# A change to a kernel

A Trainium2 kernel in Tile. Each change is traced through the code before it is run; then its result is given, and at the end why.

## The inputs

From the reference program:

~~~python
D_MODEL = 1024
BATCH = 1
SEQ = 256
DEPTH = 1
ATTN_HEADS = 8
ATTN_WIDTH = D_MODEL // 2
ATTN_HEAD_DIM = ATTN_WIDTH // ATTN_HEADS
MLSTM_HEADS = 4
MLSTM_WIDTH = D_MODEL - ATTN_WIDTH
MLSTM_HEAD_DIM = MLSTM_WIDTH // MLSTM_HEADS
IN_COLS = 3 * ATTN_WIDTH + 2 * MLSTM_WIDTH
CONV_WIDTH = 4
MLSTM_CHUNK = 64
MOBA_BLOCK = 256
MOBA_TOPK = 3
MOBA_QCHUNK = 32
D_FF = ((8 * D_MODEL // 3 + 127) // 128) * 128
N_MOD = 9
EPS = 1e-6
kernel_name = 'hymba_moba_mlstm_macaron_adaln'
_first_inputs = setup_inputs
_narrow_inputs = setup_inputs
~~~

The reference program's inputs, by name, type and shape:

~~~text
x: float32 [1, 256, 1024]
c: float32 [1, 1024]
w_ada: float32 [1, 1024, 9216]
b_ada: float32 [1, 9216]
ffn1_norm: float32 [1, 1024]
ffn1_w_gate: float32 [1, 1024, 2816]
ffn1_w_up: float32 [1, 1024, 2816]
ffn1_w_down: float32 [1, 2816, 1024]
mix_norm: float32 [1, 1024]
w_in: float32 [1, 1024, 2560]
conv_w: float32 [1, 4, 512]
conv_b: float32 [1, 512]
w_q_m: float32 [1, 4, 128, 128]
w_k_m: float32 [1, 4, 128, 128]
w_v_m: float32 [1, 4, 128, 128]
w_if: float32 [1, 1536, 8]
b_if: float32 [1, 8]
mlstm_norm: float32 [1, 512]
mlstm_skip: float32 [1, 512]
attn_norm: float32 [1, 512]
w_out: float32 [1, 1024, 1024]
ffn2_norm: float32 [1, 1024]
ffn2_w_gate: float32 [1, 1024, 2816]
ffn2_w_up: float32 [1, 1024, 2816]
ffn2_w_down: float32 [1, 2816, 1024]
final_norm: float32 [1024]
~~~

## The kernel

This version passes the check below.

~~~python
from contextlib import ExitStack
import numpy as np
import concourse.bass as bass
import concourse.tile as tile
from concourse import mybir
from concourse._compat import with_exitstack
from concourse.masks import make_identity
F32 = mybir.dt.float32
F32R = mybir.dt.float32r
BF16 = mybir.dt.bfloat16
AF = mybir.ActivationFunctionType
ALU = mybir.AluOpType
AX = mybir.AxisListType
P = 128
T = 256
D = 1024
ND = 8
NF = 22
NFA = (8, 0, 3)
W = T + 2
NH = 4
AH = 8
EPS = 1e-6
NEG = -1e30
C_BADA = 0
C_N1 = 72
C_N2 = 80
C_N3 = 88
C_NF = 96
C_CW = 104
C_CB = 120
C_MN = 124
C_SK = 128
C_AN = 132
C_BIF = 136
NSM = 137
@with_exitstack
def layer(ctx: ExitStack, tc: tile.TileContext, i, out: bass.AP):
    nc = tc.nc
    act, dve, pool, pe, sp = nc.scalar, nc.vector, nc.gpsimd, nc.tensor, nc.sync
    cst = ctx.enter_context(tc.tile_pool(name="cst", bufs=1))
    wp = ctx.enter_context(tc.tile_pool(name="wp", bufs=1))
    tmp = ctx.enter_context(tc.tile_pool(name="tmp", bufs=3))
    psp = ctx.enter_context(tc.tile_pool(name="psp", bufs=1, space=bass.MemoryType.PSUM))
    cnt = [0]
    def nm(s):
        cnt[0] += 1
        return f"{s}_{cnt[0]}"
    BANKS = {"b": 2, "m": 3, "a": 3}
    def bank(tag):
        return psp.tile([P, 512], F32, tag=tag, name=nm("ps" + tag), bufs=BANKS[tag])
    def t256(tag="t", dt=F32, bufs=2):
        return tmp.tile([P, T], dt, tag=tag, name=nm(tag), bufs=bufs)
    def as32(ap):
        return ap.bitcast(F32)
    def const(shape, dt, name):
        return cst.tile(shape, dt, tag=name, name=name)
    def dma(out, in_):
        return tc.keep_in_program_order(sp.dma_start(out, in_))
    c_row = wp.tile([1, D], F32, tag="ada", name="c_row", bufs=3)
    x_sb = const([P, ND, T], F32, "x")
    sm = const([P, NSM], F32, "sm")
    dma(c_row, i["c"])
    dma(x_sb[:, 0:4], i["x"][:, 0:4])
    dma(x_sb[:, 4:8], i["x"][:, 4:8])
    dma(sm, i["small"])
    eps_t = const([P, 1], F32, "eps")
    dve.memset(eps_t, EPS)
    warm = const([P, 1], F32, "warm")
    act.activation(warm, eps_t, AF.Ln)
    ones_m = const([P, P], F32, "ones_m")
    dve.memset(ones_m, 1.0 / D)
    ones_1 = const([1, P], F32, "ones_1")
    dve.memset(ones_1, 1.0)
    c_bc = const([P, D], F32, "c_bc")
    for k in range(2):
        pc = bank("m")
        pe.matmul(pc, ones_1, c_row[:, k * 512:(k + 1) * 512], start=True, stop=True)
        act.activation(c_bc[:, k * 512:(k + 1) * 512], pc, AF.Copy)
    ident = const([P, P], F32, "ident")
    make_identity(nc, ident)
    ident_b = const([P, P], BF16, "ident_b")
    make_identity(nc, ident_b)
    maskq = const([P, P], BF16, "maskq")
    pool.memset(maskq, 0.0)
    pool.affine_select(out=maskq, in_=maskq, compare_op=ALU.is_ge, fill=NEG, base=0,
                       pattern=[[-1, P]], channel_multiplier=1)
    maskt = const([P, T], F32, "maskt")
    pool.memset(maskt, 0.0)
    pool.affine_select(out=maskt, in_=maskt, compare_op=ALU.is_ge, fill=NEG, base=0,
                       pattern=[[1, T]], channel_multiplier=-1)
    ohc = const([P, NH, NH], F32, "ohc")
    pool.memset(ohc, 0.0)
    for h in range(NH):
        pool.memset(ohc[:, h, h:h + 1], 1.0)
    oh32 = const([36, NH, P], F32, "oh32")
    pool.memset(oh32, 0.0)
    for base in (0, 32):
        pool.affine_select(out=oh32, in_=oh32, compare_op=ALU.not_equal, fill=1.0, base=base,
                           pattern=[[1, NH], [0, P]], channel_multiplier=-1)
    ohr = const([36, NH, P], F32R, "ohr")
    dve.tensor_copy(ohr, oh32)
    SP = 1024
    def load(src):
        n = src.shape[-1]
        raw = wp.tile([P, 2048], F32, tag="raw", name=nm("raw"), bufs=4)
        dma(raw[:, 0:n], src)
        return raw[:, 0:n]
    def split(raw):
        parts = []
        n = raw.shape[-1]
        for b in range(0, n, SP):
            m = min(SP, n - b)
            hi = wp.tile([P, SP], F32R, tag="whi", name=nm("whi"), bufs=5)
            lo = wp.tile([P, SP], F32R, tag="wlo", name=nm("wlo"), bufs=5)
            src = raw[:, b:b + m]
            act.activation(hi[:, 0:m], src, AF.Copy)
            dve.tensor_tensor(lo[:, 0:m], src, as32(hi[:, 0:m]), ALU.subtract)
            parts.append((hi, lo))
        return parts
    def part(w, b0, n):
        hi, lo = w[b0 // SP]
        b0 %= SP
        return hi[:, b0:b0 + n], lo[:, b0:b0 + n]
    def mm3(ps, w, b0, xh, xl, start, stop):
        hi, lo = part(w, b0, P)
        pe.matmul(ps, hi, xh, start=start, stop=False, skip_group_check=True)
        pe.matmul(ps, lo, xh, start=False, stop=False, skip_group_check=True)
        pe.matmul(ps, hi, xl, start=False, stop=stop, skip_group_check=True)
    mod = const([P, 72], F32, "mod")
    b1 = const([P, 72], F32, "b1")
    dve.tensor_scalar(b1, sm[:, 0:72], 1.0, None, ALU.add)
    gs = [const([P, ND], F32, f"gs{k}") for k in range(3)]
    sh = [const([P, ND], F32, f"sh{k}") for k in range(3)]
    gt = [const([P, ND], F32, f"gt{k}") for k in range(3)]
    NCOL = [C_N1, C_N2, C_N3]
    def ada(col, on_pool=False):
        t = wp.tile([P, D], F32, tag="ada", name=nm("ada"), bufs=3)
        dma(t, i["ada"][col])
        if on_pool:
            pr = wp.tile([P, D], F32, tag="prod", name=nm("prod"), bufs=1)
            pool.tensor_tensor(pr, t, c_bc, ALU.mult)
            junk = wp.tile([P, D], BF16, tag="junk2", name=nm("junk"), bufs=1)
            act.activation(junk, pr, AF.Copy, accum_out=mod[:, col:col + 1])
        else:
            junk = wp.tile([P, D], BF16, tag="junk", name=nm("junk"), bufs=1)
            dve.scalar_tensor_tensor(junk, t, 1.0, c_bc, ALU.mult, ALU.mult,
                                     accum_out=mod[:, col:col + 1])
    def ada_norm_fin(k, a, b):
        s0 = 24 * k
        dve.tensor_tensor(sh[k][:, a:b], mod[:, s0 + a:s0 + b], sm[:, s0 + a:s0 + b], ALU.add)
        t = tmp.tile([P, ND], F32, tag="fin", name=nm("fin"), bufs=2)
        dve.tensor_tensor(t[:, a:b], mod[:, s0 + 8 + a:s0 + 8 + b], b1[:, s0 + 8 + a:s0 + 8 + b], ALU.add)
        dve.tensor_tensor(gs[k][:, a:b], t[:, a:b], sm[:, NCOL[k] + a:NCOL[k] + b], ALU.mult)
    def ada_gate_fin(k):
        s0 = 24 * k + 16
        dve.tensor_tensor(gt[k], mod[:, s0:s0 + 8], b1[:, s0:s0 + 8], ALU.add)
        if k != 1:
            dve.tensor_scalar(gt[k], gt[k], 0.5, None, ALU.mult)
    def norm_jobs(k, on_pool=False):
        r = [lambda c=c: ada(24 * k + c, on_pool) for c in range(16)]
        return r + [lambda: ada_norm_fin(k, 0, 8)]
    def gate_jobs(k, on_pool=False):
        r = [lambda c=c: ada(24 * k + 16 + c, on_pool) for c in range(8)]
        return r + [lambda: ada_gate_fin(k)]
    def newton(r0, v, shape, tag):
        q = tmp.tile(shape, F32, tag="nw" + tag, name=nm("nw"), bufs=1)
        dve.scalar_tensor_tensor(q, r0, -0.5, r0, ALU.mult, ALU.mult)
        dve.tensor_tensor(q, q, v, ALU.mult)
        dve.scalar_tensor_tensor(r0, q, 1.5, r0, ALU.add, ALU.mult)
    def rstd_of(parts, scale=1.0, tag="m"):
        ps = bank(tag)[:, 0:T]
        for n, s in enumerate(parts):
            pe.matmul(ps, ones_m, s, start=(n == 0), stop=(n == len(parts) - 1))
        v = t256("rv", bufs=1)
        dve.tensor_scalar(v, ps, scale, EPS, ALU.mult, ALU.add)
        r = t256("rr", bufs=2)
        l = t256("rl", bufs=1)
        act.activation(l, ps, AF.Ln, bias=eps_t, scale=scale)
        act.activation(r, l, AF.Exp, scale=-0.5)
        newton(r, v, [P, T], "x")
        return r
    hh = const([P, ND, W], F32R, "hh")
    hl = const([P, ND, W], F32R, "hl")
    def norm_h(k, d, r):
        t = t256("ht")
        dve.scalar_tensor_tensor(t, x_sb[:, d], gs[k][:, d:d + 1], r, ALU.mult, ALU.mult)
        act.activation(hh[:, d, 0:T], t, AF.Identity, bias=sh[k][:, d:d + 1])
        dve.scalar_tensor_tensor(hl[:, d, 0:T], t, sh[k][:, d:d + 1], as32(hh[:, d, 0:T]), ALU.add, ALU.subtract)
    def pre_h(k, d):
        act.activation(hh[:, d, 0:T], x_sb[:, d], AF.Copy, scale=gs[k][:, d:d + 1])
        dve.scalar_tensor_tensor(hl[:, d, 0:T], x_sb[:, d], gs[k][:, d:d + 1], as32(hh[:, d, 0:T]),
                                 ALU.mult, ALU.subtract)
    def pre_shift(k):
        for c in range(2):
            act.activation(hh[:, :, T + c], sh[k], AF.Copy)
            dve.tensor_tensor(hl[:, :, T + c], sh[k], as32(hh[:, :, T + c]), ALU.subtract)
    def hilo(hi, lo, src):
        act.activation(hi, src, AF.Copy)
        dve.tensor_tensor(lo, src, as32(hi), ALU.subtract)
    acc = const([P, T], F32, "acc")
    def add_sq(d, eng):
        s = t256("sq", bufs=3)
        act.activation(s, x_sb[:, d], AF.Square)
        if d == 0:
            eng.tensor_copy(acc, s)
        elif d < ND - 1:
            eng.tensor_tensor(acc, acc, s, ALU.add)
        return s
    def residual(d, ps, g, k):
        dve.scalar_tensor_tensor(x_sb[:, d], ps, g[:, d:d + 1], x_sb[:, d], ALU.mult, ALU.add)
        if k is None:
            s = add_sq(d, pool)
            pool.tensor_scalar(fin_u[0][:, d], x_sb[:, d], sm[:, C_NF + d:C_NF + d + 1], None, ALU.mult)
            return s
        if d == ND - 1:
            s = add_sq(d, pool)
            pre_h(k, d)
        else:
            pre_h(k, d)
            s = add_sq(d, pool)
        return s
    fin_u = [None]
    def finish(gh, gl, ft, g, u):
        s = t256("sl")
        act.activation(s, g, AF.Silu)
        m = t256("gm")
        dve.tensor_tensor(m, s, u, ALU.mult)
        hilo(gh[:, ft], gl[:, ft], m)
    def finish_pre(gh, gl, ft, g, u, r):
        c = tmp.tile([P, 1], F32, tag="col", name=nm("col"), bufs=3)
        act.activation(c, g[:, T:T + 1], AF.Copy)
        t = t256("ht")
        dve.tensor_tensor(t, r, g[:, 0:T], ALU.mult)
        s = t256("sl")
        act.activation(s, t, AF.Silu, bias=c)
        t2 = t256("ht")
        dve.tensor_tensor(t2, r, u[:, 0:T], ALU.mult)
        m = t256("gm")
        dve.scalar_tensor_tensor(m, t2, u[:, T:T + 1], s, ALU.add, ALU.mult)
        hilo(gh[:, ft], gl[:, ft], m)
    ring = ["b", "m", "a", "b", "m", "a", "m", "a"]
    def ffn(k, src, side, nxt):
        guA, guB, dn = src
        nfa = NFA[k]
        with tc.tile_pool(name=f"g{k}", bufs=1) as gp:
            gh = gp.tile([P, NF, T], F32R, name=f"gh{k}")
            gl = gp.tile([P, NF, T], F32R, name=f"gl{k}")
            if k == 0:
                ps = [bank(t) for t in ring]
                r = r1
                for d in range(ND):
                    for c in (d, 8 + d):
                        ada(c)
                    ada_norm_fin(0, d, d + 1)
                    raw = load(guA[d])
                    norm_h(k, d, r)
                    w = split(raw)
                    for ft in range(nfa):
                        for g in range(2):
                            b0 = (ft * 2 + g) * P
                            mm3(ps[ft][:, g * T:(g + 1) * T], w, b0, hh[:, d, 0:T], hl[:, d, 0:T],
                                start=(d == 0 and g == 0), stop=(d == ND - 1))
                for ft in range(nfa):
                    finish(gh, gl, ft, ps[ft][:, 0:T], ps[ft][:, T:2 * T])
            else:
                ps = [bank(t) for t in ("a", "a", "a", "m", "b", "b")]
                for d in range(ND):
                    if d % 2 == 0:
                        w = split(load(guA[d // 2]))
                    for n in range(6):
                        mm3(ps[n][:, 0:W], w, (d % 2 * 6 + n) * P, hh[:, d], hl[:, d],
                            start=(d == 0), stop=(d == ND - 1))
                r = rstd_of([acc, nxt_sq[0]])
                for d in range(ND):
                    norm_h(k, d, r)
                for ft in range(nfa):
                    finish_pre(gh, gl, ft, ps[2 * ft], ps[2 * ft + 1], r)
            for ft in range(nfa, NF):
                side()
                w = split(load(guB[ft - nfa]))
                pb = bank(ring[ft % 8])
                for d in range(ND):
                    for g in range(2):
                        b0 = (d * 2 + g) * P
                        mm3(pb[:, g * T:(g + 1) * T], w, b0, hh[:, d, 0:T], hl[:, d, 0:T],
                            start=(d == 0 and g == 0), stop=(d == ND - 1))
                finish(gh, gl, ft, pb[:, 0:T], pb[:, T:2 * T])
            if nxt is not None:
                pre_shift(nxt)
            w = None
            for d in range(ND):
                pd = bank(ring[d % 8])
                for ft in range(NF):
                    b = d * NF + ft
                    if b % 16 == 0:
                        side()
                        w = split(load(dn[b // 16]))
                    mm3(pd[:, 0:T], w, (b % 16) * P, gh[:, ft], gl[:, ft],
                        start=(ft == 0), stop=(ft == NF - 1))
                nxt_sq[0] = residual(d, pd[:, 0:T], gt[k], nxt)
    nxt_sq = [None]
    def sider(jobs, n):
        def side():
            for _ in range(n):
                if jobs:
                    jobs.pop(0)()
        return side
    for d in range(ND):
        s = add_sq(d, dve)
    r1 = rstd_of([acc, s])
    jobs = gate_jobs(0) + norm_jobs(1) + gate_jobs(1)
    ffn(0, (i["guA1"], i["guB1"], i["dn1"]), sider(jobs, 2), 1)
    while jobs:
        jobs.pop(0)()
    with tc.tile_pool(name="mix", bufs=1) as mp:
        mixer(tc, nc, i, mp, locals())
    with tc.tile_pool(name="fin", bufs=1) as fp:
        u = fin_u[0] = fp.tile([P, ND, T], F32, name="u_out")
        jobs = gate_jobs(2)
        ffn(2, (i["guA2"], i["guB2"], i["dn2"]), sider(jobs, 1), None)
        r = rstd_of([acc, nxt_sq[0]])
        for d in range(ND):
            (pool if d in (2, 5) else dve).tensor_tensor(u[:, d], u[:, d], r, ALU.mult)
            if d % 2 == 1:
                sp.dma_start(out[:, d - 1:d + 1], u[:, d - 1:d + 1])
def mixer(tc, nc, i, mp, L):
    act, dve, pool, pe, sp = nc.scalar, nc.vector, nc.gpsimd, nc.tensor, nc.sync
    nm, bank, t256, as32, dma = L["nm"], L["bank"], L["t256"], L["as32"], L["dma"]
    load, split, part, mm3, hilo = L["load"], L["split"], L["part"], L["mm3"], L["hilo"]
    sm, hh, hl, tmp, eps_t = L["sm"], L["hh"], L["hl"], L["tmp"], L["eps_t"]
    norm_h, residual, newton, rstd_of = L["norm_h"], L["residual"], L["newton"], L["rstd_of"]
    ident, ident_b, maskq, maskt, ohc, ohr = (L[k] for k in ("ident", "ident_b", "maskq", "maskt", "ohc", "ohr"))
    acc, nxt_sq = L["acc"], L["nxt_sq"]
    def mt(shape, name, dt=F32, tag=None, bufs=1):
        return mp.tile(shape, dt, name=nm(name), tag=tag or name, bufs=bufs)
    raws = [load(i["wxm"][c]) for c in range(2)]
    wT = mt([P, 12, P], "wT", tag="B")
    dma(wT, i["wmT"])
    wv = mt([P, NH, P], "wv")
    dma(wv, i["wv_m"])
    wif = mt([P, 12, 40], "wif")
    dma(wif, i["wif"])
    r = rstd_of([acc, nxt_sq[0]])
    px = [bank(t) for t in ("b", "b", "a", "a")]
    for c in range(2):
        w = split(raws[c])
        for d4 in range(4):
            d = c * 4 + d4
            for h in range(NH):
                mm3(px[h][:, 0:W], w, d4 * 512 + h * P, hh[:, d], hl[:, d], start=(d == 0), stop=(d == 7))
    for d in range(ND):
        norm_h(1, d, r)
    jobs = L["norm_jobs"](2, True)
    def side(n):
        for _ in range(n):
            if jobs:
                jobs.pop(0)()
    pg = bank("m")
    for h in range(NH):
        pe.matmul(pg[:, h * 40:(h + 1) * 40], wT[:, h], wif[:, h * 3], start=(h == 0), stop=False,
                  skip_group_check=True)
        pe.matmul(pg[:, h * 40:(h + 1) * 40], wT[:, 4 + h], wif[:, h * 3 + 1], start=False, stop=True,
                  skip_group_check=True)
        pe.matmul(pg[:, 160 + h * 40:160 + (h + 1) * 40], wT[:, 8 + h], wif[:, h * 3 + 2], start=False,
                  stop=True, skip_group_check=True)
    wg = mt([P, 8, 40], "wg")
    act.activation(wg, pg[:, 0:320], AF.Copy)
    pqk = bank("m")
    for h in range(NH):
        pe.matmul(pqk[:, h * P:(h + 1) * P], wT[:, h], wT[:, 4 + h], start=(h == 0), stop=(h == NH - 1),
                  skip_group_check=True)
    wqk = mt([P, NH, P], "wqk")
    act.activation(wqk, pqk, AF.Copy, scale=float(P) ** -0.5)
    vmean = mt([P, NH], "vmean")
    dve.tensor_reduce(vmean, wv, AX.X, ALU.add)
    dve.tensor_scalar(vmean, vmean, 1.0 / P, None, ALU.mult)
    for h in range(NH):
        dve.tensor_scalar(wv[:, h], wv[:, h], vmean[:, h:h + 1], None, ALU.subtract)
    xm = mt([P, NH, T + 3], "xm", tag="A")
    dve.memset(xm[:, :, 0:3], 0.0)
    xc = mt([P, NH, T], "xc")
    for h in range(NH):
        col = tmp.tile([P, 1], F32, tag="col", name=nm("col"), bufs=3)
        act.activation(col, px[h][:, T:T + 1], AF.Copy)
        t = t256("ht")
        dve.tensor_tensor(t, r, px[h][:, 0:T], ALU.mult)
        act.activation(xm[:, h, 3:T + 3], t, AF.Identity, bias=col)
        cv = t256("gm")
        cw = C_CW + h * 4
        act.activation(cv, xm[:, h, 0:T], AF.Identity, bias=sm[:, C_CB + h:C_CB + h + 1], scale=sm[:, cw:cw + 1])
        for k in range(1, 4):
            dve.scalar_tensor_tensor(cv, xm[:, h, k:k + T], sm[:, cw + k:cw + k + 1], cv, ALU.mult, ALU.add)
        act.activation(xc[:, h], cv, AF.Silu)
    pgt = bank("m")
    for h in range(NH):
        pe.matmul(pgt[0:40, 0:T], wg[:, 4 + h], xm[:, h, 3:T + 3], start=(h == 0), stop=False,
                  skip_group_check=True)
        pe.matmul(pgt[0:40, 0:T], wg[:, h], xc[:, h], start=False, stop=(h == NH - 1), skip_group_check=True)
    gi = mt([NH, T], "gi", tag="R0")
    gf = mt([NH, T], "gf", tag="R1")
    act.activation(gf, pgt[32:36, 0:T], AF.Identity, bias=sm[32:36, C_BIF:C_BIF + 1])
    act.activation(gi, pgt[0:4, 0:T], AF.Identity, bias=sm[0:4, C_BIF:C_BIF + 1])
    ee = mt([NH, T], "ee", tag="R2")
    dve.scalar_tensor_tensor(ee, gf, -1.0, gf, ALU.mult, ALU.min)
    act.activation(ee, ee, AF.Exp)
    u1 = mt([NH, T], "u1", tag="R3")
    dve.tensor_scalar(u1, ee, 1.0, None, ALU.add)
    lg = mt([NH, T], "lg", tag="R4")
    act.activation(lg, u1, AF.Ln)
    dve.scalar_tensor_tensor(u1, u1, -1.0, ee, ALU.add, ALU.subtract)
    dve.tensor_tensor(lg, lg, u1, ALU.subtract)
    dve.scalar_tensor_tensor(gf, gf, 0.0, lg, ALU.min, ALU.subtract)
    F = mt([NH, T], "F", tag="R2")
    dve.tensor_tensor_scan(F, gf, gf, 0.0, ALU.add, ALU.bypass)
    na = mt([NH, T], "na", tag="R3")
    dve.tensor_tensor(na, F, gi, ALU.subtract)
    nM = mt([NH, T], "nM", tag="R4")
    dve.tensor_tensor_scan(nM, na, na, 0.0, ALU.min, ALU.bypass)
    em = mt([NH, T], "em", tag="R1")
    dve.tensor_tensor(em, nM, F, ALU.subtract)
    act.activation(em, em, AF.Exp)
    rows = mt([36, T], "rows", F32R)
    dve.tensor_scalar(rows, maskt[0:36], 0.0, None, ALU.mult)
    def spread(src):
        act.activation(rows[0:4], src, AF.Copy)
        dve.tensor_tensor(rows[32:36], src, as32(rows[0:4]), ALU.subtract)
    pa = bank("m")
    for s in range(2):
        pe.matmul(pa[:, s * 4:s * 4 + 4], na[:, s * P:(s + 1) * P], ident[0:4, 0:4], start=(s == 0), stop=(s == 1),
                  skip_group_check=True)
    nac = mt([P, 8], "nac")
    dve.tensor_copy(nac, pa[:, 0:8])
    spread(nM)
    vm = mt([P, 2, NH, P], "vm")
    for s in range(2):
        pv = bank("m")
        for h in range(NH):
            pe.matmul(pv[:, h * P:(h + 1) * P], xm[:, h, 3 + s * P:3 + (s + 1) * P], wv[:, h],
                      start=(h == 0), stop=(h == NH - 1), skip_group_check=True)
        act.activation(vm[:, s], pv, AF.Copy)
    prow = bank("m")
    cn = mt([P, NH, T], "cn")
    for h in range(NH):
        pq = bank("m")
        pe.matmul(pq[:, 0:T], wqk[:, h], xc[:, h], start=True, stop=False, skip_group_check=True)
        pe.matmul(pq[:, T:2 * T], ohr[:, h], rows, start=False, stop=True, skip_group_check=True)
        qk = t256("qk")
        act.activation(qk, pq[:, 0:T], AF.Copy)
        wE = mt([P, 384], "wE", bufs=2)
        for s in range(2):
            n = T - s * P
            dve.scalar_tensor_tensor(wE[:, s * T:s * T + n], pq[:, T + s * P:2 * T], nac[:, s * 4 + h:s * 4 + h + 1],
                                     maskt[:, 0:n], ALU.subtract, ALU.min)
        act.activation(wE, wE, AF.Exp)
        pS = bank("m")
        pe.matmul(pS[:, 0:T], xc[:, h, 0:P], qk, start=True, stop=False, skip_group_check=True)
        pe.matmul(pS[:, T:384], xc[:, h, P:T], qk[:, P:T], start=False, stop=True, skip_group_check=True)
        dve.tensor_tensor(wE, wE, pS[:, 0:384], ALU.mult)
        pn = bank("m")
        pe.matmul(pn[:, 0:T], vm[:, 0, h], wE[:, 0:T], start=True, stop=False, skip_group_check=True)
        pe.matmul(pn[:, P:T], vm[:, 1, h], wE[:, T:384], start=False, stop=True, skip_group_check=True)
        pe.matmul(prow[0:4, 0:T], ohc[:, h], wE[:, 0:T], start=(h == 0), stop=False, skip_group_check=True)
        pe.matmul(prow[0:4, P:T], ohc[:, h], wE[:, T:384], start=False, stop=(h == NH - 1), skip_group_check=True)
        act.activation(cn[:, h], pn[:, 0:T], AF.Copy)
        s = t256("sq", bufs=3)
        act.activation(s, pn[:, 0:T], AF.Square)
        pe.matmul(prow[0:4, T:2 * T], ohc[:, h], s, start=False, stop=(h == NH - 1), skip_group_check=True)
    dd = mt([NH, T], "dd", tag="R2")
    dve.tensor_copy(dd, prow[0:4, 0:T])
    dve.scalar_tensor_tensor(dd, dd, -1.0, dd, ALU.mult, ALU.max)
    dve.tensor_tensor(dd, dd, em, ALU.max)
    rd = mt([NH, T], "rd", tag="R0")
    dve.reciprocal(rd, dd)
    vv = mt([NH, T], "vv", tag="R2")
    dve.scalar_tensor_tensor(vv, prow[0:4, T:2 * T], 1.0 / P, rd, ALU.mult, ALU.mult)
    dve.tensor_tensor(vv, vv, rd, ALU.mult)
    dve.tensor_scalar(vv, vv, EPS, None, ALU.add)
    rs = mt([NH, T], "rs", tag="R1")
    act.activation(rs, vv, AF.Ln)
    act.activation(rs, rs, AF.Exp, scale=-0.5)
    newton(rs, vv, [NH, T], "r")
    dve.tensor_tensor(rs, rs, rd, ALU.mult)
    spread(rs)
    sc = 64 ** -0.5
    qa = mt([P, 4, T], "qa", tag="B")
    ka = mt([P, 4, T], "ka")
    va = mt([P, 2, 512], "va")
    oa = mt([P, 4, T + 3], "oa", tag="A")
    prs = {}
    def qk_pair(j):
        w = split(load(i["wqk"][j]))
        pb = bank("b")
        for d in range(8):
            for g in range(2):
                b0 = (d * 2 + g) * P
                mm3(pb[:, g * T:(g + 1) * T], w, b0, hh[:, d, 0:T], hl[:, d, 0:T],
                    start=(d == 0 and g == 0), stop=(d == 7))
        act.activation(qa[:, j], pb[:, 0:T], AF.Copy)
        act.activation(ka[:, j], pb[:, T:2 * T], AF.Copy)
    def scores(j):
        ps = [bank("a"), bank("a")]
        for e in range(2):
            rows = slice(e * 64, e * 64 + 64)
            pe.matmul(ps[e][:, 0:P], qa[rows, j, 0:P], ka[rows, j, 0:P], start=True, stop=False,
                      skip_group_check=True)
            pe.matmul(ps[e][:, P:384], qa[rows, j, P:T], ka[rows, j], start=False, stop=False,
                      skip_group_check=True)
        for e in range(2):
            pe.matmul(ps[e][:, 0:P], ident_b, maskq, start=False, stop=True, skip_group_check=True)
            pe.matmul(ps[e][:, T:384], ident_b, maskq, start=False, stop=True, skip_group_check=True)
        mx = tmp.tile([P, 4], F32, tag="mx", name=nm("mx"), bufs=2)
        for e in range(2):
            dve.tensor_reduce(mx[:, e:e + 1], ps[e][:, 0:P], AX.X, ALU.max, negate=True)
            dve.tensor_reduce(mx[:, 2 + e:3 + e], ps[e][:, P:384], AX.X, ALU.max, negate=True)
        dve.tensor_scalar(mx, mx, sc, None, ALU.mult)
        pr = mt([P, 2, 384], "pr", bufs=2)
        su = tmp.tile([P, 4], F32, tag="su", name=nm("su"), bufs=2)
        ri = tmp.tile([P, 4], F32, tag="ri", name=nm("ri"), bufs=2)
        for e in range(2):
            act.activation(pr[:, e, 0:P], ps[e][:, 0:P], AF.Exp, bias=mx[:, e:e + 1], scale=sc,
                           accum_out=su[:, e:e + 1])
            act.activation(pr[:, e, P:384], ps[e][:, P:384], AF.Exp, bias=mx[:, 2 + e:3 + e], scale=sc,
                           accum_out=su[:, 2 + e:3 + e])
        dve.reciprocal(ri, su)
        for e in range(2):
            dve.tensor_scalar(pr[:, e, 0:P], pr[:, e, 0:P], ri[:, e:e + 1], None, ALU.mult)
            dve.tensor_scalar(pr[:, e, P:384], pr[:, e, P:384], ri[:, 2 + e:3 + e], None, ALU.mult)
        prs[j] = pr
    def values(c):
        w = split(load(i["wv"][c]))
        pb = bank("b")
        for d in range(8):
            hi, lo = part(w, d * T, T)
            for s in range(2):
                ss = slice(s * P, (s + 1) * P)
                o = pb[:, s * T:(s + 1) * T]
                pe.matmul(o, hh[:, d, ss], hi, start=(d == 0 and s == 0), stop=False, skip_group_check=True)
                pe.matmul(o, hh[:, d, ss], lo, start=False, stop=False, skip_group_check=True)
                pe.matmul(o, hl[:, d, ss], hi, start=False, stop=(d == 7), skip_group_check=True)
        act.activation(va[:, :, c * T:(c + 1) * T], pb.rearrange("p (s c) -> p s c", s=2), AF.Copy)
    def weigh(j):
        pr = prs[j]
        po = bank("b")
        for e in range(2):
            h = j * 2 + e
            rows = slice(e * 64, e * 64 + 64)
            pt = bank("a")
            for b in range(3):
                pe.transpose(pt[:, b * P:(b + 1) * P], pr[:, e, b * P:(b + 1) * P], ident)
            pT = mt([P, 384], "pT", bufs=2)
            act.activation(pT, pt[:, 0:384], AF.Copy)
            vs = slice(h * 64, h * 64 + 64)
            pe.matmul(po[rows, 0:T], va[:, 0, vs], pT[:, 0:T], start=True, stop=False, skip_group_check=True)
            pe.matmul(po[rows, P:T], va[:, 1, vs], pT[:, T:384], start=False, stop=True, skip_group_check=True)
        act.activation(oa[:, j, 0:T], po[:, 0:T], AF.Copy)
    zs = mt([P, NH, T], "zs")
    def z_pair(j):
        w = split(load(i["wz"][j]))
        pb = bank("b")
        for d in range(8):
            for g in range(2):
                b0 = (d * 2 + g) * P
                mm3(pb[:, g * T:(g + 1) * T], w, b0, hh[:, d, 0:T], hl[:, d, 0:T],
                    start=(d == 0 and g == 0), stop=(d == 7))
        act.activation(zs[:, 2 * j:2 * j + 2], pb, AF.Silu)
    qk_pair(0)
    side(2)
    scores(0)
    qk_pair(1)
    side(2)
    scores(1)
    values(0)
    side(2)
    weigh(0)
    qk_pair(2)
    side(2)
    scores(2)
    values(1)
    side(2)
    weigh(1)
    qk_pair(3)
    side(2)
    scores(3)
    z_pair(0)
    side(2)
    weigh(2)
    z_pair(1)
    side(9)
    weigh(3)
    mh, ml = hh, hl
    for h in range(NH):
        t1 = t256("ht")
        dve.scalar_tensor_tensor(t1, cn[:, h], sm[:, C_MN + h:C_MN + h + 1], zs[:, h], ALU.mult, ALU.mult)
        t2 = t256("gm")
        dve.scalar_tensor_tensor(t2, xc[:, h], sm[:, C_SK + h:C_SK + h + 1], zs[:, h], ALU.mult, ALU.mult)
        pb = bank("m")
        pe.matmul(pb[:, 0:T], ohr[:, h], rows, start=True, stop=True)
        dve.tensor_tensor(t1, t1, pb[:, 0:T], ALU.mult)
        dve.tensor_tensor(t1, t1, t2, ALU.add)
        hilo(mh[:, 4 + h, 0:T], ml[:, 4 + h, 0:T], t1)
    acc2 = mt([P, T], "acc2")
    for j in range(4):
        s = t256("sq", bufs=3)
        act.activation(s, oa[:, j, 0:T], AF.Square)
        if j == 0:
            pool.tensor_copy(acc2, s)
        elif j < 3:
            pool.tensor_tensor(acc2, acc2, s, ALU.add)
    r2 = rstd_of([acc2, s], 2.0, "a")
    for j in range(4):
        t1 = t256("ht")
        dve.scalar_tensor_tensor(t1, oa[:, j, 0:T], sm[:, C_AN + j:C_AN + j + 1], r2, ALU.mult, ALU.mult)
        hilo(mh[:, j, 0:T], ml[:, j, 0:T], t1)
    po = [bank(t) for t in ("b", "b", "m", "m")]
    for n, c in enumerate((2, 3, 0, 1)):
        w = split(load(i["wout"][c]))
        for k2 in range(2):
            k = c * 2 + k2
            for d in range(8):
                mm3(po[d // 2][:, (d % 2) * T:(d % 2 + 1) * T], w, (k2 * 8 + d) * P, mh[:, k, 0:T], ml[:, k, 0:T],
                    start=(n == 0 and k2 == 0 and d % 2 == 0), stop=(n == 3 and k2 == 1))
    side(99)
    L["pre_shift"](2)
    for d in range(8):
        nxt_sq[0] = residual(d, po[d // 2][:, (d % 2) * T:(d % 2 + 1) * T], L["gt"][1], 2)
def _pack(a):
    f = np.float32
    def c(x):
        return np.ascontiguousarray(x)
    def cols(v):
        return v.reshape(-1, P).T
    r = {}
    r["x"] = c(a["x"][0].T.reshape(ND, P, T).transpose(1, 0, 2))
    r["c"] = c(a["c"].reshape(1, D))
    r["ada"] = c(a["w_ada"][0].T.reshape(72, P, D))
    sm = np.zeros((P, NSM), f)
    sm[:, 0:72] = cols(a["b_ada"][0])
    sm[:, C_N1:C_N1 + 8] = cols(a["ffn1_norm"][0])
    sm[:, C_N2:C_N2 + 8] = cols(a["mix_norm"][0])
    sm[:, C_N3:C_N3 + 8] = cols(a["ffn2_norm"][0])
    sm[:, C_NF:C_NF + 8] = cols(a["final_norm"])
    sm[:, C_CW:C_CW + 16] = a["conv_w"][0].reshape(4, NH, P).transpose(2, 1, 0).reshape(P, 16)
    sm[:, C_CB:C_CB + 4] = cols(a["conv_b"][0])
    sm[:, C_MN:C_MN + 4] = cols(a["mlstm_norm"][0])
    sm[:, C_SK:C_SK + 4] = cols(a["mlstm_skip"][0])
    sm[:, C_AN:C_AN + 4] = cols(a["attn_norm"][0])
    sm[0:4, C_BIF] = a["b_if"][0][0:4]
    sm[32:36, C_BIF] = a["b_if"][0][4:8]
    r["small"] = sm
    for n, k, nfa, per in (("1", "ffn1", NFA[0], 1), ("2", "ffn2", NFA[2], 2)):
        gu = np.stack([a[f"{k}_w_gate"][0], a[f"{k}_w_up"][0]])
        gu = gu.reshape(2, ND, P, NF, P)
        ga = gu[:, :, :, :nfa].transpose(1, 2, 3, 0, 4).reshape(ND // per, per, P, nfa * 2 * P)
        r["guA" + n] = c(ga.transpose(0, 2, 1, 3).reshape(ND // per, P, -1))
        r["guB" + n] = c(gu[:, :, :, nfa:].transpose(3, 2, 1, 0, 4).reshape(NF - nfa, P, 2048))
        dn = a[f"{k}_w_down"][0].reshape(NF, P, ND, P).transpose(2, 0, 1, 3)
        r["dn" + n] = c(dn.reshape(11, 16, P, P).transpose(0, 2, 1, 3).reshape(11, P, 2048))
    wi = a["w_in"][0].reshape(ND, P, 20, P)
    def kouter(w):
        return c(w.reshape(2, 4, P, 512).transpose(0, 2, 1, 3).reshape(2, P, 2048))
    r["wqk"] = c(np.stack([wi[:, :, 0:4], wi[:, :, 4:8]]).transpose(3, 2, 1, 0, 4).reshape(4, P, 2048))
    r["wv"] = c(wi[:, :, 8:12].reshape(ND, P, 2, T).transpose(2, 1, 0, 3).reshape(2, P, 2048))
    r["wxm"] = kouter(wi[:, :, 12:16])
    r["wz"] = c(wi[:, :, 16:20].reshape(ND, P, 2, 2, P).transpose(2, 1, 0, 3, 4).reshape(2, P, 2048))
    r["wout"] = c(a["w_out"][0].reshape(4, 2, P, D).transpose(0, 2, 1, 3).reshape(4, P, 2048))
    q, k, v = a["w_q_m"][0], a["w_k_m"][0], a["w_v_m"][0]
    wm = np.concatenate([q.transpose(0, 2, 1), k.transpose(0, 2, 1), v.transpose(0, 2, 1)])
    r["wmT"] = c(wm.transpose(1, 0, 2))
    r["wv_m"] = c(v.transpose(1, 0, 2))
    wif = np.zeros((P, 12, 40), f)
    w = a["w_if"][0].reshape(12, P, 8).transpose(1, 0, 2)
    wif[:, :, 0:4] = w[:, :, 0:4]
    wif[:, :, 32:36] = w[:, :, 4:8]
    r["wif"] = wif
    return r
def kernel(**inputs):
    import concourse.bacc as bacc
    from concourse.bass_utils import run_bass_kernel_spmd
    arrays = _pack({k: np.asarray(v) for k, v in inputs.items()})
    nc = bacc.Bacc("TRN2", target_bir_lowering=False, num_devices=1)
    ins = {k: nc.dram_tensor("in_" + k, v.shape, mybir.dt.from_np(v.dtype), kind="ExternalInput").ap()
           for k, v in arrays.items()}
    out = nc.dram_tensor("out", (P, ND, T), F32, kind="ExternalOutput").ap()
    with tile.TileContext(nc) as tc:
        layer(tc, ins, out)
    r = run_bass_kernel_spmd(nc, [{"in_" + k: v for k, v in arrays.items()}], core_ids=[0])
    o = r.results[0]["out"]
    return np.ascontiguousarray(o.transpose(2, 1, 0).reshape(1, T, D))
~~~

## The check

Each version is built for the chip and then run in the instruction-level simulator with its race detector on. The run must end, and the outputs must be finite and agree with the reference within bounds. A version can fail by a data race, a semaphore race, a deadlock, NaN or inf, wrong values, a read of memory that it has not written, or a refusal by the build. The simulator fills memory that was never written with NaN and refuses most reads of bytes that still belong to an earlier tile. Tile gives a tile its slot at its first write; tiles of one tag take their slots in the order in which the code first writes them, while other ready work may be reordered; a deadlock over slots is found when the kernel is built.

## Change 1, to the kernel above

~~~diff
--- before.py
+++ after.py
@@ -57,6 +57,8 @@
         return cst.tile(shape, dt, tag=name, name=name)
     def dma(out, in_):
         return tc.keep_in_program_order(sp.dma_start(out, in_))
+    def tables(name):
+        tc.keep_in_program_order(act.preload_act_table_set(name))
     c_row = wp.tile([1, D], F32, tag="ada", name="c_row", bufs=3)
     x_sb = const([P, ND, T], F32, "x")
     sm = const([P, NSM], F32, "sm")
@@ -66,19 +68,21 @@
     dma(sm, i["small"])
     eps_t = const([P, 1], F32, "eps")
     dve.memset(eps_t, EPS)
-    warm = const([P, 1], F32, "warm")
-    act.activation(warm, eps_t, AF.Ln)
+    tables("natural_log_exp_and_others")
     ones_m = const([P, P], F32, "ones_m")
     dve.memset(ones_m, 1.0 / D)
     ones_1 = const([1, P], F32, "ones_1")
     dve.memset(ones_1, 1.0)
+    ident = const([P, P], F32, "ident")
+    make_identity(nc, ident)
+    pw = bank("a")
+    for _ in range(5):
+        pe.matmul(pw[:, 0:P], ident, ident, start=True, stop=True)
     c_bc = const([P, D], F32, "c_bc")
     for k in range(2):
         pc = bank("m")
         pe.matmul(pc, ones_1, c_row[:, k * 512:(k + 1) * 512], start=True, stop=True)
         act.activation(c_bc[:, k * 512:(k + 1) * 512], pc, AF.Copy)
-    ident = const([P, P], F32, "ident")
-    make_identity(nc, ident)
     ident_b = const([P, P], BF16, "ident_b")
     make_identity(nc, ident_b)
     maskq = const([P, P], BF16, "maskq")
@@ -101,10 +105,11 @@
     ohr = const([36, NH, P], F32R, "ohr")
     dve.tensor_copy(ohr, oh32)
     SP = 1024
-    def load(src):
+    def load(src, cuts=1):
         n = src.shape[-1]
         raw = wp.tile([P, 2048], F32, tag="raw", name=nm("raw"), bufs=4)
-        dma(raw[:, 0:n], src)
+        for k in range(cuts):
+            dma(raw[:, k * n // cuts:(k + 1) * n // cuts], src[:, k * n // cuts:(k + 1) * n // cuts])
         return raw[:, 0:n]
     def split(raw):
         parts = []
@@ -158,17 +163,17 @@
         if k != 1:
             dve.tensor_scalar(gt[k], gt[k], 0.5, None, ALU.mult)
     def norm_jobs(k, on_pool=False):
-        r = [lambda c=c: ada(24 * k + c, on_pool) for c in range(16)]
+        r = [lambda c=c: ada(24 * k + c, on_pool or c % 2) for c in range(16)]
         return r + [lambda: ada_norm_fin(k, 0, 8)]
     def gate_jobs(k, on_pool=False):
-        r = [lambda c=c: ada(24 * k + 16 + c, on_pool) for c in range(8)]
+        r = [lambda c=c: ada(24 * k + 16 + c, on_pool or c % 2) for c in range(8)]
         return r + [lambda: ada_gate_fin(k)]
     def newton(r0, v, shape, tag):
         q = tmp.tile(shape, F32, tag="nw" + tag, name=nm("nw"), bufs=1)
         dve.scalar_tensor_tensor(q, r0, -0.5, r0, ALU.mult, ALU.mult)
         dve.tensor_tensor(q, q, v, ALU.mult)
         dve.scalar_tensor_tensor(r0, q, 1.5, r0, ALU.add, ALU.mult)
-    def rstd_of(parts, scale=1.0, tag="m"):
+    def rstd_of(parts, scale=1.0, tag="m", pre=True):
         ps = bank(tag)[:, 0:T]
         for n, s in enumerate(parts):
             pe.matmul(ps, ones_m, s, start=(n == 0), stop=(n == len(parts) - 1))
@@ -176,6 +181,8 @@
         dve.tensor_scalar(v, ps, scale, EPS, ALU.mult, ALU.add)
         r = t256("rr", bufs=2)
         l = t256("rl", bufs=1)
+        if pre:
+            tables("natural_log_exp_and_others")
         act.activation(l, ps, AF.Ln, bias=eps_t, scale=scale)
         act.activation(r, l, AF.Exp, scale=-0.5)
         newton(r, v, [P, T], "x")
@@ -250,10 +257,10 @@
                 ps = [bank(t) for t in ring]
                 r = r1
                 for d in range(ND):
-                    for c in (d, 8 + d):
-                        ada(c)
+                    ada(d, d > 0)
+                    ada(8 + d)
+                    raw = load(guA[d], 2 if d == 0 else 1)
                     ada_norm_fin(0, d, d + 1)
-                    raw = load(guA[d])
                     norm_h(k, d, r)
                     w = split(raw)
                     for ft in range(nfa):
@@ -261,8 +268,7 @@
                             b0 = (ft * 2 + g) * P
                             mm3(ps[ft][:, g * T:(g + 1) * T], w, b0, hh[:, d, 0:T], hl[:, d, 0:T],
                                 start=(d == 0 and g == 0), stop=(d == ND - 1))
-                for ft in range(nfa):
-                    finish(gh, gl, ft, ps[ft][:, 0:T], ps[ft][:, T:2 * T])
+                late = [lambda ft=ft: finish(gh, gl, ft, ps[ft][:, 0:T], ps[ft][:, T:2 * T]) for ft in range(nfa)]
             else:
                 ps = [bank(t) for t in ("a", "a", "a", "m", "b", "b")]
                 for d in range(ND):
@@ -274,11 +280,15 @@
                 r = rstd_of([acc, nxt_sq[0]])
                 for d in range(ND):
                     norm_h(k, d, r)
-                for ft in range(nfa):
-                    finish_pre(gh, gl, ft, ps[2 * ft], ps[2 * ft + 1], r)
+                late = [lambda ft=ft: finish_pre(gh, gl, ft, ps[2 * ft], ps[2 * ft + 1], r) for ft in range(nfa)]
             for ft in range(nfa, NF):
-                side()
+                if late:
+                    late.pop(0)()
                 w = split(load(guB[ft - nfa]))
+                if late:
+                    late.pop(0)()
+                else:
+                    side()
                 pb = bank(ring[ft % 8])
                 for d in range(ND):
                     for g in range(2):
@@ -306,9 +316,15 @@
                 if jobs:
                     jobs.pop(0)()
         return side
+    sqs = []
     for d in range(ND):
-        s = add_sq(d, dve)
-    r1 = rstd_of([acc, s])
+        s = t256("sq", bufs=3) if d % 2 else t256("gm")
+        if d % 2:
+            dve.tensor_tensor(s, x_sb[:, d], x_sb[:, d], ALU.mult)
+        else:
+            act.activation(s, x_sb[:, d], AF.Square)
+        sqs.append(s)
+    r1 = rstd_of(sqs, pre=False)
     jobs = gate_jobs(0) + norm_jobs(1) + gate_jobs(1)
     ffn(0, (i["guA1"], i["guB1"], i["dn1"]), sider(jobs, 2), 1)
     while jobs:
~~~

### Trace

1. Hunks in order.
 - `tables(name)`: new ACT table preload, kept in program order.
 - Prologue: `warm` replaced by a preload; `ident` is built earlier; five matmuls write `pw` (tag "a", one PSUM bank), never read.
 - `load(src, cuts=1)`: one or more DMAs into a "raw" tile.
 - `norm_jobs`, `gate_jobs`: odd columns go to Pool, using tags "prod" and "junk2".
 - `rstd_of`: optional preload before Ln.
 - `ffn` k=0: `ada(d, d > 0)`, load moved before `ada_norm_fin`, two cuts for d=0.
 - `ffn`: `finish` and `finish_pre` become the list `late`, popped inside the `guB` loop; `side()` runs only when `late` is empty.
 - Start: eight squares held in `sqs`, tags "gm" (2 slots) and "sq" (3 slots); `acc` is not used there.

2. Warm matmuls: is `ident` written before they read it? `make_identity(nc, ident)` now stands above them. Output `pw[:, 0:P]` is 128 fp32 columns, 512 bytes of a 2 KiB bank, with start=True. Tag "a" has 3 slots and `pw` has no later accessor, so its slot returns after the fifth matmul. The eight banks of k=0 (b 2, m 3, a 3) can follow. Closed.

3. Preload of "natural_log_exp_and_others": the Trainium skill's ScalarE page says this set holds both exp and ln, and that the back end places a load before every activation needing one. The later Silu and Square do not rely on this preload for their values. No data tile is touched.

4. `load` with cuts=2: `guA1[0]` has n = 8*2*128 = 2048. Cuts are 0:1024 and 1024:2048, disjoint and complete. With cuts=1 the range is 0:n. `split` reads both halves and Tile tracks both writers. Closed.

5. Ada on Pool: `pool.tensor_tensor(pr, t, c_bc, ALU.mult)` has SBUF operands only, and ACT then accumulates into `mod[:, col:col+1]`. "prod" and "junk2" have one slot each, and every reader directly follows its writer in the code. For d=0, `ada(0, False)` uses DVE. `c_bc` is written before. `on_pool or c % 2` gives 0 or 1, used only as a truth value. Closed.

6. `sqs`: "gm" receives s0, s2, s4, s6 in two slots; "sq" receives s1, s3, s5, s7 in three. Does s4 wait for a release that can never come? Its slot is s0's, whose last reader is the first matmul of `rstd_of`, later in the code on PE. That matmul needs s0, `ones_m` and an "m" bank, none of which depends on s4, so it is ready work that may be placed earlier. s6 waits for the matmul on s2, and s7 for the one on s1; each depends only on earlier squares. No cycle. The sum uses start at n=0 and stop at n=7. `acc` is next written in `residual` at d=0 through `tensor_copy`, before any read.

7. `late` and banks for k=0. `ps` uses the ring b,m,a,b,m,a,m,a. At ft=8 `finish` 0 and 1 are popped, then `bank("b")` takes the slot of `ps[0]`, already read by `finish` 0. At ft=9 `finish` 2 and 3 are popped and "m" takes that of `ps[1]`. At ft=11 `finish` 6 and 7 empty the list. By ft=8+n, 2n+2 entries are traced, so banks are always ahead. The lambda binds `ft` by default argument and `ps` is not rebound in the function, so the values are right. Later down matmuls read `gh[:, 0..7]` after these writes.

8. `late` and banks for k=2: `nfa` is 3. At ft=3 `finish_pre` 0 and 1 are popped; ring[3] is "b", whose two slots hold `ps[4]` and `ps[5]`. Their reader `finish_pre` 2 is traced at ft=4, after the first "b" write of ft=3. Its inputs are `r`, `ps[4]` and `ps[5]`, none from ft=3's bank, so it can be moved forward as ready work. No cycle is visible from the lines.

9. The number of `side()` calls: does the job list still get far enough? Jobs for k=0 are `gate_jobs(0) + norm_jobs(1) + gate_jobs(1)`: 9 + 17 + 9 = 35. `ada_norm_fin(1, 0, 8)`, the only writer of `sh[1]` and `gs[1]`, is job 26. Before the change, the `guB` loop ran ft=8..21, 14 calls of `sider(jobs, 2)`, 28 jobs, so job 26 preceded `pre_shift(1)`.
 After it:
 - ft=8, 9, 10, 11: both positions pop `late` (8 entries), no `side()`.
 - ft=12: `late` is empty, first position does nothing, `else: side()` runs jobs 1 and 2.
 - ft=16: fifth call, jobs 9 and 10.
 - ft=21: tenth call, jobs 19 and 20.
 Then comes `if nxt is not None: pre_shift(nxt)` with nxt=1, at 20 jobs.

10. What `pre_shift(1)` reads: `act.activation(hh[:, :, T + c], sh[k], AF.Copy)` with `sh[1]`. Does any other line write `sh[1]`? `const([P, ND], F32, "sh1")` only names the tile; there is no memset, and `ada_norm_fin(0, ...)` writes `sh[0]`. The writer, job 26, is traced only at the thirteenth call. In the down loop, b=0 gives jobs 21-22, b=16 gives 23-24, and b=32 (d=1, ft=10) gives 25-26. A dependency tracker sees the read first, so the later write cannot feed it.

11. The same gap hits `residual(0, ...)`: it calls `pre_h(1, 0)`, reading `gs[1][:, 0:1]` after 24 jobs, still unwritten. `gt[0]` is safe, because job 9 falls in the fifth call. For k=2, calls in the `guB` loop are 18 of one job each, against 9 jobs, and `nxt` is None, so that side is fine.

12. Weighing: the banks, the square slots and the preload show no fault. The read of `sh[1]` in `pre_shift(1)` before its only writer is certain on every schedule, since it follows from trace order. A read of a never-written tile is expected to be met first, whether at scheduling or in simulation, ahead of any NaN in the outputs.

Verdict before the run: it reads memory that it has not written, or goes out of bounds (chance of passing: 3 in 100).

### Result

The version read memory that it had not written, or went out of bounds.

~~~text
RuntimeError: Attempt to read data for sbuf tensor sh1_137 (id: 26) accessed memory that's uninitialized
~~~

## Trying a fix

Steps 9 and 10 found it: sh1_137 (id: 26) is `sh[1]`, read in `pre_shift(1)` after 20 jobs. A repair must trace job 26 first. Separately, step 8's move is blocked: `finish(3)` precedes `finish_pre` 2 in tag "sl" yet needs its "b" bank.

~~~diff
--- before.py
+++ after.py
@@ -271,5 +271,5 @@
                 late = [lambda ft=ft: finish(gh, gl, ft, ps[ft][:, 0:T], ps[ft][:, T:2 * T]) for ft in range(nfa)]
             else:
-                ps = [bank(t) for t in ("a", "a", "a", "m", "b", "b")]
+                ps = [bank(t) for t in ("b", "b", "a", "a", "a", "m")]
                 for d in range(ND):
                     if d % 2 == 0:
@@ -327,5 +327,5 @@
     r1 = rstd_of(sqs, pre=False)
     jobs = gate_jobs(0) + norm_jobs(1) + gate_jobs(1)
-    ffn(0, (i["guA1"], i["guB1"], i["dn1"]), sider(jobs, 2), 1)
+    ffn(0, (i["guA1"], i["guB1"], i["dn1"]), sider(jobs, 3), 1)
     while jobs:
         jobs.pop(0)()
~~~

Ten calls of three jobs trace 30 before `pre_shift(1)`; job 26 falls in the ninth, so `sh[1]` and `gs[1]` are written before both reads. With ("b", "b", "a", "a", "a", "m"), `finish_pre` 0 frees both "b" banks before ft=3, and `finish_pre` 2 precedes the first further "a" bank at ft=5. Bank counts and SBUF space are unchanged. The remaining risk is a fault hidden behind the first, such as one at the table preloads. Chance of passing: 87 in 100.

The patched version passed the check.

The run confirms the cure: the writer job now comes ahead of its readers; the patched version was not run on a chip. Each `side()` call in the first `ffn` now carries up to three jobs. "step 8's move is blocked" is false as stated: before finishing ft=3, `finish_pre` 2 can make its "col" and "ht" writes, which free the bank of `ps[4]`. By the code the bank reorder was thus not needed, and no run tested it alone.

## Why change 1 failed

A tile's writer must be emitted before its readers: by the code, a dependency tracker can make a read wait only for writes emitted earlier. Before the change, 14 calls of two jobs gave 28 ahead of `pre_shift(1)`, two more than needed.

On a chip the read would also precede the only write, so leftover SBUF bytes would enter the shift columns and the scaled `hh`; by the code this harms the result (not run).

The trace in hindsight. The forecast before the first run was right. Steps 9 and 10 decided it; step 11 adds `gs[1]`.

Step 8 goes too far in "so it can be moved forward as ready work": the "sl" and "gm" tiles of `finish_pre` 2 come after those of `finish` for ft=3, which needs the new "b" bank. Only its "col" write and its two "ht" writes can go ahead; the "col" and first "ht" writes are the only readers of `ps[4]`, which frees one "b" slot, so by the code no cycle follows. The patched version changes that bank order, so its run does not test this. Its run agrees with steps 2 and 6 on the warm matmuls and the eight squares, which the patch leaves as they were.

To carry over. When a change alters how often or where a job queue is drained, count the jobs run before each fixed reader and compare with the position of the job that writes its tile.
